# A change to a kernel

A Trainium2 kernel in Tile. Each change is traced through the code before it is run; then its result is given, and at the end why.

## The inputs

From the reference program:

~~~python
D_MODEL = 2048
BATCH = 1
SEQ = 512
DEPTH = 1
HEAD_DIM = 64
RWKV_WIDTH = 3 * D_MODEL // 8
POOL_WIDTH = D_MODEL // 4
SB_WIDTH = D_MODEL - RWKV_WIDTH - POOL_WIDTH
D_MIX = RWKV_WIDTH + POOL_WIDTH + SB_WIDTH
RWKV_HEADS = RWKV_WIDTH // HEAD_DIM
SB_HEADS = SB_WIDTH // HEAD_DIM
DECAY_RANK = 64
ICLR_RANK = 64
POOL_WINDOWS = (2, 4, 8, 16)
POOL_GROUPS = len(POOL_WINDOWS)
POOL_GROUP_WIDTH = POOL_WIDTH // POOL_GROUPS
SB_BLOCK = 128
RMS_EPS = 1e-6
GN_EPS = 64e-5
A_COLS = 4 * RWKV_WIDTH + DECAY_RANK + ICLR_RANK
B_COLS = 2 * POOL_WIDTH
C_COLS = 4 * SB_WIDTH
IN_COLS = A_COLS + B_COLS + C_COLS
kernel_name = "hymba_rwkv7_pool_stickbreak"
_first_inputs = setup_inputs
_narrow_inputs = setup_inputs
~~~

The reference program's inputs, by name, type and shape:

~~~text
x: float32 [1, 512, 2048]
norm_g: float32 [1, 2048]
w_in: float32 [1, 2048, 7296]
mu_a: float32 [1, 3200]
w_up: float32 [1, 64, 768]
w0: float32 [1, 768]
a_up: float32 [1, 64, 768]
a0: float32 [1, 768]
k_k: float32 [1, 768]
k_a: float32 [1, 768]
r_k: float32 [1, 12, 64]
gn_g: float32 [1, 768]
gn_b: float32 [1, 768]
pool_w: float32 [1, 4, 128, 128]
pool_scale: float32 [1, 512]
qn_g: float32 [1, 64]
kn_g: float32 [1, 64]
w_out: float32 [1, 2048, 2048]
~~~

## The kernel

This version passes the check below. Parts that the changes do not touch are left out, as marked.

~~~python
import math
from contextlib import ExitStack, contextmanager
import concourse.bass as bass
import concourse.tile as tile
from concourse import mybir
from concourse._compat import with_exitstack
F32 = mybir.dt.float32
F32R = mybir.dt.float32r
AF = mybir.ActivationFunctionType
ALU = mybir.AluOpType
P = 128
D = 2048
T = 512
HD = 64
C = 64
NC_ = T // C
KT = D // P
NPAIR = 6
NPOOL = 4
WINDOWS = (2, 4, 8, 16)
RMS_EPS = 1e-6
GN_EPS = 64e-5
V_G = 0
V_MU = 16
V_W0 = 41
V_A0 = 47
V_KK = 53
V_KA = 59
V_RK = 65
V_GNG = 71
V_GNB = 77
V_PS = 83
V_QN = 87
V_KN = 88
NV = 89
K_ID = 0
K_ONE = 128
K_STRICT = 256
K_INCL = 320
K_ICNT = 384
K_UNIT = 448
NK = 449
NFIRST = 3
BANKS = {"pj": 2, "g": 3, "c": 2, "y": 1}
MARGIN = 2.5
TIGHT = 0.5
AHEAD = 300
EVACUATE = 25
DL = 4.0
SCAN = 150
TP = 15
def tile_order():
    tiles = [("wdad", 0)]
    for p in range(NPAIR):
        tiles += [("k", p), ("r", p)] if p == 0 else []
        tiles += [("cq", p), ("ck", p), ("cv", p), ("cg", p)]
        tiles += [("k", p + 1), ("r", p + 1)] if p + 1 < NPAIR else []
        tiles += [("v", p), ("ga", p)]
    for g in range(NPOOL):
        tiles += [("pu", g), ("pg", g)]
    return tiles
def tile_column(kind, i):
    rw, dec, pool = 768, 64, 512
    a_cols = 4 * rw + 2 * dec
    base = {
        "r": 0, "k": rw, "v": 2 * rw, "ga": 3 * rw, "wdad": 4 * rw,
        "pu": a_cols, "pg": a_cols + pool,
        "cq": a_cols + 2 * pool, "ck": a_cols + 2 * pool + rw,
        "cv": a_cols + 2 * pool + 2 * rw, "cg": a_cols + 2 * pool + 3 * rw,
    }[kind]
    return base + i * P
TILES = tile_order()
TILE_INDEX = {t: n for n, t in enumerate(TILES)}
MU_TILES = [t for t in TILES if t[0] in ("wdad", "k", "r", "v", "ga")]
MU_INDEX = {t: n for n, t in enumerate(MU_TILES)}
Y_TILE = {("a", i): i for i in range(6)} | {("b", i): 6 + i for i in range(4)} | {("c", i): 10 + i for i in range(6)}
Y_ORDER = [0, 1, 2, 3, 4, 10, 11, 12, 13, 14, 6, 7, 8, 9, 5, 15]
class Pace:
    def __init__(self):
        self.now = 0.0
        self.ready = {}
        self.read = {}
        self.busy = {"dve": [], "act": [], "pool": []}
        self.slots = {}
        self.queue = 0.0
        self.urgent = False
    @staticmethod
    def key(a):
        return a.tensor.name if hasattr(a, "tensor") else a.name
    @staticmethod
    def free(a):
        n = 1
        for e in a.shape[1:]:
            n *= e
        return n
    def place(self, eng, at, cost):
        q = self.busy[eng]
        i, t = 0, at
        for i, (b, e) in enumerate(q):
            if e <= t:
# ... lines 101 to 123 left out
    def record(self, eng, f, out, ins):
        at = self.now
        for a in ins:
            at = max(at, self.ready.get(self.key(a), 0.0))
        if self.urgent:
            end = at + 0.9 + self.cost(eng, f, out, ins)
        else:
            end = self.place(eng, at, self.cost(eng, f, out, ins))
        self.ready[self.key(out)] = end + 0.12
        for a in ins:
            k = self.key(a)
            self.read[k] = max(self.read.get(k, 0.0), end)
    def matmul(self, out, lhsT, rhs):
        n = self.free(rhs)
        m = self.free(lhsT)
        if rhs.dtype == F32R:
            c = max(n / 2400.0 + 0.010, 0.19 * m / 128)
        else:
            c = max(4 * max(n, 64) / 2400.0, 0.214 if m > 64 else 0.1) * (0.6 if m <= 64 or rhs.shape[0] <= 64 else 1.0)
        self.now += c + 0.004
        self.ready[self.key(out)] = self.now + 0.28
    def transfer(self, out, src):
        at = max(self.now, self.ready.get(self.key(src), 0.0))
        if at < self.now + 1.0:
            at = self.queue = max(at, self.queue) + 0.45
        self.ready[self.key(out)] = at + DL
    def bank(self, tag, bufs, nm):
        q = self.slots.setdefault(tag, [])
        if len(q) >= bufs:
            q.remove(min(q, key=lambda k: self.read.get(k, 1e9)))
        q.append(nm)
    def bank_at(self, tag, bufs):
        q = self.slots.get(tag, [])
        if len(q) < bufs:
            return 0.0
        return min(self.read.get(k, 1e9) for k in q)
class Timed:
    def __init__(self, engine, eng, pace):
        self.engine, self.eng, self.pace = engine, eng, pace
    def __getattr__(self, f):
        call = getattr(self.engine, f)
        if f == "preload_act_table_set":
            return call
        def issue(*args, **kw):
            aps = [a for a in list(args) + list(kw.values()) if hasattr(a, "shape")]
            out = kw["out"] if "out" in kw else args[0]
            ins = [a for a in aps if a is not out]
            if f != "memset":
                self.pace.record(self.eng, f, out, ins)
            return call(*args, **kw)
        return issue
@with_exitstack
def hybrid_trunk_kernel(ctx: ExitStack, tc: tile.TileContext, x, xT, w_in, w_out, vecs, consts, up_w, pool_w, out):
# ... lines 177 to 180 left out
    def dma(out, in_, queue=nc.sync):
        pace.transfer(out, in_)
        queue.dma_start(out=out, in_=in_)
    cp = ctx.enter_context(tc.tile_pool(name="cp", bufs=1))
    hp = ctx.enter_context(tc.tile_pool(name="hp", bufs=1))
    wp = ctx.enter_context(tc.tile_pool(name="wp", bufs=2))
    yp = ctx.enter_context(tc.tile_pool(name="yp", bufs=1))
    rp = ctx.enter_context(tc.tile_pool(name="rp", bufs=1))
    ap = ctx.enter_context(tc.tile_pool(name="ap", bufs=1))
    tp = ctx.enter_context(tc.tile_pool(name="tp", bufs=TP))
    dr = ctx.enter_context(tc.tile_pool(name="dr", bufs=2, space=bass.MemoryType.DRAM))
    ps = ctx.enter_context(tc.tile_pool(name="ps", bufs=1, space=bass.MemoryType.PSUM))
    uid = [0]
    def name(s):
        uid[0] += 1
        return f"{s}_{uid[0]}"
    TW = T + 16
    def tmpr(s="tr"):
        return tp.tile([P, TW], F32R, tag="t", name=name(s))[:, 0:T]
    def tmp(s="t", cols=T):
        return tp.tile([P, TW], F32, tag="t", name=name(s))[:, 0:cols]
    def bank(tag, s):
        t = ps.tile([P, 512], F32, tag=tag, bufs=BANKS[tag], name=name(s))
        pace.bank(tag, BANKS[tag], Pace.key(t))
        return t
    def pj():
        return bank("pj", "pj")
    def gb(s="g"):
        return bank("g", s)
    def cb(s="c"):
        return bank("c", s)
    vec = cp.tile([P, NV], F32, name="vec")
    dma(out=vec, in_=vecs)
    kon = cp.tile([P, NK], F32, name="kon")
    ident = kon[:, K_ID:K_ID + P]
    bone = kon[:, K_ONE:K_ONE + P]
    strict = kon[:, K_STRICT:K_STRICT + C]
    incl = kon[:, K_INCL:K_INCL + C]
    unit = kon[:, K_UNIT:K_UNIT + 1]
    ones_c = cp.tile([P, P], F32, name="ones_c")
    dve.memset(ones_c, 1.0)
    bone_r = cp.tile([P, P], F32R, name="bone_r")
    bmean_r = cp.tile([P, P], F32R, name="bmean_r")
    fresh = cp.tile([P, T], F32, name="fresh")
    pool.memset(fresh, 1.0)
    pool.memset(fresh[:, 0:T:C], 0.0)
    biases = cp.tile([P, 4], F32, name="biases")
    for i, b in enumerate((RMS_EPS, GN_EPS, -0.5, 0.0)):
        dve.memset(biases[:, i:i + 1], b)
    eps_rms, eps_gn, neg_half = biases[:, 0:1], biases[:, 1:2], biases[:, 2:3]
    nvec = cp.tile([P, 20], F32, name="nvec")
    def load_constants():
        dma(out=kon, in_=consts)
        dve.tensor_copy(out=bone_r, in_=bone)
        dve.tensor_scalar(bmean_r, bone, 1.0 / HD, None, ALU.mult)
        dve.tensor_scalar(nvec[:, 0:12], vec[:, V_W0:V_W0 + 12], -1.0, None, ALU.mult)
        dve.tensor_scalar(nvec[:, 13:19], vec[:, V_KA:V_KA + 6], -1.0, 1.0, ALU.mult, ALU.add)
        dve.tensor_scalar(nvec[:, 12:13], vec[:, V_QN:V_QN + 1], HD ** -0.5, None, ALU.mult)
    amr_flats = [rp.tile([P, NC_ * 4 * C], F32, tag=f"amr{i}", name=f"amr{i}") for i in range(2)]
    amrs = [a.rearrange("p (c a t) -> p c a t", c=NC_, a=4) for a in amr_flats]
    lt_flats = [rp.tile([P, NC_ * 2 * C], F32, tag=f"lt{i}", name=f"lt{i}") for i in range(2)]
    lts = [a.rearrange("p (c h t) -> p c h t", c=NC_, h=2) for a in lt_flats]
    hh = [hp.tile([P, T], F32R, tag=f"hh{k}", name=f"hh{k}") for k in range(KT)]
    hl = [hp.tile([P, T], F32R, tag=f"hl{k}", name=f"hl{k}") for k in range(KT)]
    rstd = cp.tile([P, T], F32, name="rstd")
    xsum = cp.tile([P, 2, 4], F32, name="xsum")
    warm = ps.tile([P, 512], F32, tag="pj", bufs=BANKS["pj"], name="warm")
    for _ in range(11):
        pe.matmul(warm[:, 0:P], ones_c, ones_c, start=True, stop=True)
    xk = []
    raw0 = {}
    KQ = 4
    for pl, tag, parts in ((ap, "q2", 1), (ap, "k2", 1), (ap, "w30", 1), (rp, "bk", 2), (rp, "bkt", 2), (rp, "rx", 2),
                           (rp, "uv", 2), (None, "amr", 3), (ap, "w20", 1), (ap, "w21", 1)):
        if pl is None:
            xt = amr_flats[1][:, 0:parts * T].rearrange("p (k t) -> p k t", k=parts)
        else:
            xt = pl.tile([P, parts, T], F32, tag=tag, bufs=2 if tag in ("bk", "rx") else 1, name=name("x"))
        k = len(xk)
        dma(out=xt, in_=xT[k:k + parts].rearrange("k p t -> p k t"))
        xk += [xt[:, i, :] for i in range(parts)]
        for n in range(NFIRST if len(xk) > 2 else 1):
            j = n if len(xk) > 2 else len(xk) - 1
            kq = 0 if len(xk) < 4 else (len(xk) - 1) // KQ
            if (kq, j) not in raw0:
                raw0[kq, j] = tmp("fr")
                dma(out=raw0[kq, j], in_=w_in[j, :, kq * KQ * P:(kq + 1) * KQ * P])
    def load_h(k):
        g = vec[:, V_G + k:V_G + k + 1]
        act.activation(hh[k], xk[k], AF.Copy, scale=g)
        dve.scalar_tensor_tensor(hl[k], xk[k], g, hh[k].bitcast(F32), ALU.mult, ALU.subtract)
    def row_sums():
        for i in range(8):
            xs = lt_flats[i % 2]
            dma(out=xs, in_=x[(i // 2) * P:(i // 2 + 1) * P, (i % 2) * (D // 2):(i % 2 + 1) * (D // 2)])
            act.activation(xs, xs, AF.Square, accum_out=xsum[:, i % 2, i // 2:i // 2 + 1])
    def newton_rsqrt(ms, eps, bias, t=None):
        y0 = tmp("y0")
        act.activation(y0, ms, AF.Ln, bias=bias)
        act.activation(y0, y0, AF.Exp, scale=-0.5)
        t = tmp("nt") if t is None else t
        act.activation(t, y0, AF.Square)
        dve.scalar_tensor_tensor(t, ms, eps, t, ALU.add, ALU.mult)
        act.activation(t, t, AF.Copy, scale=-0.5, bias=1.5)
        return y0, t
    def emit_rstd():
        rt = cp.tile([P, 3, 4], F32, name="rt")
        ms, y0, t = rt[:, 0, :], rt[:, 1, :], rt[:, 2, :]
        dve.tensor_tensor(ms, xsum[:, 0, :], xsum[:, 1, :], ALU.add)
        dve.tensor_scalar(ms, ms, 1.0 / D, RMS_EPS, ALU.mult, ALU.add)
        act.activation(y0, ms, AF.Ln)
        act.activation(y0, y0, AF.Exp, scale=-0.5)
        dve.tensor_tensor(t, y0, y0, ALU.mult)
        dve.tensor_tensor(t, ms, t, ALU.mult)
        dve.tensor_scalar(t, t, -0.5, 1.5, ALU.mult, ALU.add)
        dve.tensor_tensor(y0, y0, t, ALU.mult)
        dg = tmp("dg")
        for i in range(4):
            dve.tensor_scalar(dg[:, i * P:(i + 1) * P], ident, y0[:, i:i + 1], None, ALU.mult)
        rb = gb("rb")
        pe.matmul(rb, ones_c, dg, start=True, stop=True)
        dve.tensor_copy(out=rstd, in_=rb)
    tasks = []
    def mm(o, lhsT, rhs, start=True, stop=True):
        pe.matmul(o, lhsT, rhs, start=start, stop=stop)
        pace.matmul(o, lhsT, rhs)
    def transpose(o, src):
        pe.transpose(o, src, ident)
        pace.now += 0.11
        pace.ready[Pace.key(o)] = pace.now + 0.28
    def need(*tiles, tag=None, margin=MARGIN):
        def at():
            t = max([pace.ready.get(Pace.key(a), 0.0) for a in tiles] + [0.0])
            return margin + (max(t, pace.bank_at(tag, BANKS[tag])) if tag else t)
        return at
    def need2(*tiles):
        def at():
            q = pace.slots.get("g", [])
            t = max([pace.ready.get(Pace.key(a), 0.0) for a in tiles] + [0.0])
            free = sorted([pace.read.get(k, 1e9) for k in q] + [0.0] * (BANKS["g"] - len(q)))
            return MARGIN + max(t, free[1])
        return at
    @contextmanager
    def urgent():
        with tc.high_priority(offset=SCAN):
            pace.urgent = True
            yield
            pace.urgent = False
    def soon(*tiles):
        return need(*tiles, margin=-1.5)
    def spawn(gen):
        tasks.append([gen, lambda: 0.0])
    def pump(force=False):
        for t in list(tasks):
            while t in tasks and (force or t[1]() <= pace.now):
                try:
                    t[1] = next(t[0])
                except StopIteration:
                    tasks.remove(t)
                    break
                if t[1] is None:
                    t[1] = lambda: 0.0
                    break
    got = {}
    def split(src):
        h = tmpr("sh")[:, 0:src.shape[-1]]
        l = tmpr("sl")[:, 0:src.shape[-1]]
        act.copy(out=h, in_=src)
        dve.tensor_tensor(l, src, h.bitcast(F32), ALU.subtract)
        return h, l
    def block_sum(o, blocks, parts):
        mm(o, blocks, parts[0], True, False)
        mm(o, blocks, parts[1], False, True)
    HK = KT // 2
    def split_weights(src):
        raw = wp.tile([P, HK * P], F32, tag="raw", bufs=2, name=name("raw"))
        dma(out=raw, in_=src)
        wh = wp.tile([P, HK * P], F32R, tag="wh", name=name("wh"))
        wl = wp.tile([P, HK * P], F32R, tag="wl", name=name("wl"))
        act.copy(out=wh, in_=raw)
        dve.tensor_tensor(wl, raw, wh.bitcast(F32), ALU.subtract)
        return wh, wl
    def three(out_ps, ah, al, bh, bl, first, last):
        mm(out_ps, ah, bh, first, False)
        pump()
        mm(out_ps, ah, bl, False, False)
        pump()
        mm(out_ps, al, bh, False, last)
        pump()
    stream = []
    for n in range(NFIRST, len(TILES)):
        for half in range(2):
# ... lines 373 to 378 left out
    def fetch(i):
        if i < len(stream) and i not in fetched:
            with tc.high_priority(offset=AHEAD if i > 1 else 60):
                fetched[i] = split_weights(stream[i])
    def weights(i):
        fetch(i)
        fetch(i + 1)
        return fetched.pop(i)
    def project(n):
        o = pj()
        for half in range(2):
            wh, wl = weights(2 * (n - NFIRST) + half)
            for j in range(HK):
                k = half * HK + j
                sl = slice(j * P, (j + 1) * P)
                three(o, wh[:, sl], wl[:, sl], hh[k], hl[k], k == 0, k == KT - 1)
        return o
    def scaled(o):
        u = tmp("u")
        with tc.high_priority(offset=EVACUATE):
            dve.tensor_tensor(u, o, rstd, ALU.mult)
        return u
    def shifted(o, n, dst=None):
        mu = vec[:, V_MU + MU_INDEX[TILES[n]]:V_MU + MU_INDEX[TILES[n]] + 1]
        u = tmp("u", T + 1)
        pool.memset(u[:, 0:1], 0.0)
        with tc.high_priority(offset=EVACUATE):
            dve.tensor_tensor(u[:, 1:], o, rstd, ALU.mult)
        d = tmp("d")
        pool.tensor_tensor(d, u[:, :T], u[:, 1:], ALU.subtract)
        s = dst if dst is not None else d
        dve.scalar_tensor_tensor(s, d, mu, u[:, 1:], ALU.mult, ALU.add)
        return s
    def sigmoid(src, bias=None, post=None):
        e = tmp("e")
        if bias is None:
            act.activation(e, src, AF.Exp, scale=-1.0)
        else:
            act.activation(e, src, AF.Exp, scale=-1.0, bias=bias)
        pool.tensor_scalar(e, e, 1e18, None, ALU.min)
        act.activation(e, e, AF.Ln, bias=1.0)
        if post is None:
            act.activation(e, e, AF.Exp, scale=-1.0)
        else:
            act.activation(e, e, AF.Exp, scale=-1.0, bias=post)
        return e
    yt = {}
    yd = {}
    def ytile(branch, i):
        n = Y_TILE[(branch, i)]
        yt[n] = yp.tile([P, T], F32, tag=f"y{branch}{i % 2}", name=f"y{n}")
        return yt[n]
    def put_away(branch, i):
        n = Y_TILE[(branch, i)]
        if n not in Y_ORDER[-2:]:
            yd[n] = dr.tile([P, T], F32, tag=f"y{n}", bufs=1, name=f"yd{n}")
            dma(out=yd[n], in_=yt.pop(n))
    def scratch(tag, s):
        return yp.tile([P, T], F32, tag=tag, name=name(s))
    def silu_into(dst, src):
        s = sigmoid(src)
        pool.tensor_tensor(dst, src, s, ALU.mult)
    wd2 = cp.tile([P, T], F32R, name="wd2")
    ad2 = cp.tile([P, T], F32R, name="ad2")
    lo, hi = slice(0, HD), slice(HD, P)
    quad = ((0, lo, hi), (1, hi, lo))
    B = 32
    def rwkv(p):
        col = lambda v: vec[:, v + p:v + p + 1]
        amr_flat, amr, lt = amr_flats[p % 2], amrs[p % 2], lts[p % 2]
        while ("k", p) not in got or (p > 0 and not done.get(("mid", p - 1))):
            yield None
        ks = got.pop(("k", p))
        up = tmp("up", 2 * P)
        dma(out=up, in_=up_w[p])
        uph, upl = split(up)
        sq = tmp("sq")
        act.activation(sq, ks, AF.Square, scale=col(V_KK))
        sqp = split(sq)
        yield need(uph, upl, wd2, tag="g")
        dec = gb("dec")
        mm(dec, uph[:, 0:P], wd2, True, False)
        mm(dec, upl[:, 0:P], wd2, False, True)
        lam = sigmoid(dec, bias=nvec[:, p:p + 1], post=neg_half)
        yield need(ad2, tag="g")
        av = gb("av")
        mm(av, uph[:, P:2 * P], ad2, True, False)
        mm(av, upl[:, P:2 * P], ad2, False, True)
        a = sigmoid(av, bias=nvec[:, 6 + p:7 + p])
        yield need(*sqp, tag="g")
        ss = gb("ss")
        block_sum(ss, bone_r, sqp)
        rn = sq
# ... lines 472 to 475 left out
        c = tmp("c")
        dve.tensor_tensor_scan(c, fresh, lam, 0.0, ALU.mult, ALU.add)
        e = tmp("E", NC_ * (C + 1)).rearrange("p (c t) -> p c t", c=NC_)
        pool.memset(e[:, :, 0:1], 1.0)
        c3 = c.rearrange("p (c t) -> p c t", t=C)
        act.activation(e[:, :, 1:], c3, AF.Exp, scale=-1.0)
# ... lines 482 to 484 left out
        ec = rp.tile([P, NC_], F32, tag="ec", bufs=2, name=name("ec"))
        pool.tensor_copy(out=ec, in_=e[:, :, C])
        yield soon(rn)
        kkn = rn
# ... lines 489 to 491 left out
        dve.tensor_tensor(ba, kkn, a, ALU.mult)
        ba3 = ba.rearrange("p (c t) -> p c t", t=C)
        kp = a
        act.activation(a, a, AF.Identity, scale=col(V_KA), bias=nvec[:, 13 + p:14 + p])
        dve.tensor_tensor(kp, a, ks, ALU.mult)
        kp3 = kp.rearrange("p (c t) -> p c t", t=C)
        while p > 1 and not done.get(("rwkv", p - 2)):
            yield None
        bk = rp.tile([P, NC_, 2, C], F32, tag="bk", bufs=2, name=name("bk"))
        for h, s, other in quad:
            dve.scalar_tensor_tensor(bk[s, :, h, :], ba3[s], -1.0, ei3[s], ALU.mult, ALU.mult)
            dve.tensor_tensor(bk[s, :, 1 - h, :], kp3[s], ei3[s], ALU.mult)
            dve.tensor_tensor(amr[s, :, h, :], kk3[s], e[s, :, 0:C], ALU.mult)
        while ("r", p) not in got:
            yield None
        rs = got.pop(("r", p))
        r3 = rs.rearrange("p (c t) -> p c t", t=C)
        dve.tensor_tensor(amr[lo, :, 2, :], r3[lo], e[lo, :, 1:], ALU.mult)
        pool.tensor_tensor(amr[hi, :, 3, :], r3[hi], e[hi, :, 1:], ALU.mult)
        m1 = tmp("m1")
        bv = scratch(f"bv{p % 2}", "bv")
        dve.scalar_tensor_tensor(m1, rs, col(V_RK), kp, ALU.mult, ALU.mult)
        yield soon(rs)
        rx = rp.tile([P, NC_, 2, C], F32, tag="rx", bufs=2, name=name("rx"))
        ms = strict.rearrange("p (o t) -> p o t", o=1)
        mi = incl.rearrange("p (o t) -> p o t", o=1)
        for half in range(2):
            cs = slice(4 * half, 4 * half + 4)
            yield need2(*([amr_flat, bk] if half == 0 else []))
            gs = [gb("gm"), gb("gm")]
            for j in range(4):
                cc = 4 * half + j
                for h, s, other in quad:
                    mm(gs[h][:, j * P:(j + 1) * P], bk[s, cc, :, :], amr[s, cc, h:4:2, :])
            for h, s, other in quad:
                g4 = gs[h].rearrange("p (c a t) -> p c a t", c=4, a=2)
                dve.tensor_tensor(lt[s, cs, h, :], g4[s, :, 0, :], ms[s].to_broadcast([HD, 4, C]), ALU.mult)
                dve.tensor_tensor(amr[other, cs, h, :], g4[other, :, 0, :], ms[other].to_broadcast([HD, 4, C]), ALU.mult)
                dve.tensor_tensor(rx[:, cs, h, :], g4[:, :, 1, :], mi.to_broadcast([P, 4, C]), ALU.mult)
        s1 = dr.tile([32, B, B], F32, tag="s1", name=name("s1"))
        s2 = dr.tile([32, B, B], F32, tag="s2", name=name("s2"))
        s1v = s1.rearrange("(c h b) s t -> s c h b t", h=2, b=2)
        s2v = s2.rearrange("(c h b) s t -> s c h b t", h=2, b=2)
        for h in range(2):
            for b in range(2):
                r0 = h * HD + b * B
                dma(out=s1v[:, :, h, b, :], in_=lt[r0:r0 + B, :, h, b * B:(b + 1) * B])
        m1p = split(m1)
        yield need(*m1p, tag="g")
        bn = gb("bn")
        block_sum(bn, bone_r, m1p)
        act.copy(out=bv, in_=bn)
        nblk = rp.tile([P, B, B], F32, tag="bk", bufs=2, name=name("nblk"))
        xblk = tmp("xblk", 8 * B).rearrange("p (i t) -> p i t", t=B)
        s1r = s1.rearrange("k (i g) t -> g k i t", g=4)
        s2r = s2.rearrange("k (i g) t -> g k i t", g=4)
        for r in range(4):
            dma(out=nblk[r * B:(r + 1) * B], in_=s1)
        dma(out=xblk, in_=s1r)
        yield soon(xblk)
        pr = tmp("pr")
        for j in range(1, B - 1):
            m = B - 1 - j
            ni = (j + 3) // 4
            prv = pr[:, :ni * m].rearrange("p (s t) -> p s t", t=m)
            dve.tensor_tensor(prv, xblk[:, 0:ni, j:j + 1].to_broadcast([P, ni, m]),
                              nblk[:, j:j + 1, j + 1:B].to_broadcast([P, ni, m]), ALU.mult)
            dve.tensor_tensor(xblk[:, 0:ni, j + 1:B], xblk[:, 0:ni, j + 1:B], prv, ALU.add)
            if j % 6 == 0:
                yield soon(xblk)
        for r in range(4):
            dve.memset(xblk.rearrange("p i t -> p (i t)")[r * B:(r + 1) * B, r:8 * B:B + 4], 1.0)
        dma(out=s2r, in_=xblk)
        for h in range(2):
            for b in range(2):
                r0 = h * HD + b * B
                dma(out=lt[r0:r0 + B, :, h, b * B:(b + 1) * B], in_=s2v[:, :, h, b, :])
        yield soon(lt)
        xt = tmp("xt", NC_ * B)
        xt3 = xt.rearrange("p (c t) -> p c t", t=B)
        for h in range(2):
            dve.transpose(xt3[h * HD:h * HD + B], lt[h * HD:h * HD + B, :, h, 0:B])
        yield need(xt, tag="g")
        q1 = gb("q1")
        w1 = tmp("w1", NC_ * B)
        for cc in range(NC_):
            for h in range(2):
                r0 = h * HD
                mm(q1[r0 + B:r0 + 2 * B, cc * B:(cc + 1) * B], lt[r0:r0 + B, cc, h, B:C], xt3[r0:r0 + B, cc, :])
        for h in range(2):
            r0 = h * HD + B
            dve.tensor_copy(out=w1[r0:r0 + B, :], in_=q1[r0:r0 + B, :NC_ * B])
        yield need(w1, tag="g")
        q2 = gb("q2")
        for cc in range(NC_):
            for h in range(2):
                r0 = h * HD
                mm(q2[r0:r0 + B, cc * B:(cc + 1) * B], w1[r0 + B:r0 + C, cc * B:(cc + 1) * B], lt[r0 + B:r0 + C, cc, h, B:C])
        for h in range(2):
            r0 = h * HD
            dve.tensor_copy(out=lt[r0:r0 + B, :, h, B:C], in_=q2[r0:r0 + B, :NC_ * B].rearrange("p (c t) -> p c t", t=B))
        done[("mid", p)] = True
        while p > 0 and not done.get(("rwkv", p - 1)):
            yield None
        bkt = rp.tile([P, NC_, P], F32, tag="bkt", name=name("bkt"))
        for half in range(2):
            yield need(bk, tag="g")
            tr = gb("tr")
            for j in range(4):
                transpose(tr[:, j * P:(j + 1) * P], bk[:, 4 * half + j, :, :])
            act.copy(out=bkt[:, 4 * half:4 * half + 4, :], in_=tr.rearrange("p (c t) -> p c t", c=4))
        while ("v", p) not in got:
            yield None
        vs = got.pop(("v", p))
        dve.tensor_tensor(bv, bv, vs, ALU.mult)
        uv = rp.tile([P, NC_, 2, C], F32, tag="uv", name=name("uv"))
        yield need(vs, tag="g")
        vt = gb("vt")
        for j in range(4):
            transpose(vt[:, j * P:(j + 1) * P], vs[:, j * P:(j + 1) * P])
        vt4 = vt.rearrange("p (c h v) -> p c h v", c=4, h=2)
        for h, dst in ((0, hi), (1, lo)):
            for par, src in ((0, lo), (1, hi)):
                act.copy(out=uv[dst, par::2, h, :], in_=vt4[src, :, h, :])
        y = scratch("yc", "yc")
        for h, s, o in quad:
            pool.memset(uv[s, 0, h, :], 0.0)
        for cc in range(NC_):
            last = cc + 1 == NC_
            yield need(amr_flat, uv, tag="c", margin=TIGHT)
            wus = cb("wus")
            wps, ups, sps = wus[:, 0:P], wus[:, P:P + C], wus[:, 2 * P:3 * P]
            mm(wps, amr[:, cc, 0:2, :], uv[:, cc, :, :])
            wsb = rp.tile([P, C], F32, tag="wsb", bufs=2, name=name("wsb"))
            with urgent():
                dve.tensor_copy(out=wsb[lo, :], in_=wps[lo, 0:C])
                dve.tensor_copy(out=wsb[hi, :], in_=wps[hi, C:P])
                if not last:
                    se = rp.tile([P, C], F32, tag="se", bufs=2, name=name("se"))
                    for h, s, o in quad:
                        pool.tensor_scalar(se[s, :], uv[s, cc, h, :], ec[s, cc:cc + 1], None, ALU.mult)
            yield need(wsb, lt, tag="y" if cc % 4 == 0 else None, margin=TIGHT)
            mm(ups, lt[:, cc, :, :], wsb)
            if cc % 4 == 0:
                ybank = bank("y", "y")
            yps = ybank[:, (cc % 4) * P:(cc % 4 + 1) * P]
            mm(yps, uv[:, cc, :, :], amr[:, cc, 2:4, :], True, False)
            with urgent():
                dve.tensor_copy(out=uv[lo, cc, 0, :], in_=ups[lo, :])
                dve.tensor_copy(out=uv[hi, cc, 1, :], in_=ups[hi, :])
            yield need(uv, margin=TIGHT + 0.1)
            if not last:
                mm(sps, bkt[:, cc, :], uv[:, cc, :, :])
                with urgent():
                    for h, s, o in quad:
                        dve.scalar_tensor_tensor(uv[s, cc + 1, h, :], sps[s, h * C:(h + 1) * C], ec[s, cc:cc + 1], se[s, :], ALU.mult, ALU.add)
            mm(yps, uv[:, cc, :, :], rx[:, cc, :, :], False, True)
            if cc % 4 == 3:
                y4 = ybank.rearrange("p (c h t) -> p c h t", c=4, h=2)
                yo = y[:, (cc - 3) * C:(cc + 1) * C].rearrange("p (c t) -> p c t", t=C)
                for h, s, o in quad:
                    act.copy(out=yo[s], in_=y4[s, :, h, :])
        done[("rwkv", p)] = True
        yp2 = split(y)
        yield need(*yp2, tag="g")
        mu = gb("mu")
        block_sum(mu, bmean_r, yp2)
        dve.tensor_tensor(y, y, mu, ALU.subtract)
        sq = tmp("sq")
        act.activation(sq, y, AF.Square)
        sqp = split(sq)
        yield need(*sqp, tag="g")
        var = gb("var")
        block_sum(var, bmean_r, sqp)
        act.activation(sq, var, AF.Ln, bias=eps_gn)
        act.activation(sq, sq, AF.Exp, scale=-0.5)
        dve.scalar_tensor_tensor(y, y, col(V_GNG), sq, ALU.mult, ALU.mult)
        dve.scalar_tensor_tensor(y, y, col(V_GNB), bv, ALU.add, ALU.add)
        gate = yt[Y_TILE[("a", p)]]
        dve.tensor_tensor(gate, y, gate, ALU.mult)
        put_away("a", p)
        done[("gn", p)] = True
    def attention(p):
        qk = []
        for kind, gain, slot in (("cq", nvec[:, 12:13], "aq"), ("ck", vec[:, V_KN:V_KN + 1], "ak")):
            while (kind, p) not in got:
                yield None
            raw = got.pop((kind, p))
            dst = scratch(slot, kind)
            sq = tmp("qs")
            act.activation(sq, raw, AF.Square)
            sqp = split(sq)
            yield need(*sqp, tag="g")
            ms = gb("qm")
            block_sum(ms, bmean_r, sqp)
            y0, t = newton_rsqrt(ms, RMS_EPS, eps_rms, sq)
# ... lines 688 to 690 left out
        q, k = qk
        yield need(q, k)
        kr = tmpr("kr")
        act.copy(out=kr, in_=k)
        klo = tmpr("klo")
        dve.tensor_tensor(klo, k, kr.bitcast(F32), ALU.subtract)
        head = []
        for h in range(2):
            s = slice(h * HD, (h + 1) * HD)
            other = hi if h == 0 else lo
            q2 = ap.tile([P, T], F32R, tag="q2", name=name("q2"))
            k2 = ap.tile([P, T], F32R, tag="k2", name=name("k2"))
# ... lines 703 to 706 left out
            kl2 = ap.tile([P, T], F32R, tag="kl2", name=name("kl2"))
# ... lines 708 to 710 left out
            for segs, width in ((((3, 0),), 512), (((2, 0), (0, 384)), 512), (((1, 0),), 256)):
# ... lines 712 to 720 left out
                w = ap.tile([P, width], F32, tag=f"w{segs[0][0]}{h}", name=name("w"))
                act.copy(out=w, in_=z[:, 0:width])
                pool.affine_select(out=diag(w), in_=diag(w), pattern=pat, compare_op=ALU.is_gt, fill=-1e5, base=0, channel_multiplier=1)
                n = ap.tile([P, 512], F32, tag="n", bufs=2, name=name("n"))[:, 0:width]
                m = ap.tile([P, 512], F32, tag="m", bufs=1, name=name("m"))[:, 0:width]
# ... lines 726 to 739 left out
            if h == 0:
# ... lines 741 to 744 left out
                vt = ap.tile([P, 4, P], F32, tag="vt", name=name("vt"))
# ... lines 746 to 750 left out
        for js, width in (((0,), 512), ((1, 3), 512), ((2,), 256)):
            parts = []
            for h in range(2):
# ... lines 754 to 763 left out
                wt = ap.tile([P, T], F32, tag=home, name=name("wt"))[:, 0:width] if home else tmp("wt", width)
# ... lines 765 to 778 left out
    def pooling(g):
# ... lines 780 to 786 left out
        span = 1
        while span < win:
            nxt = tmp("psum", 16 + T)
            pool.memset(nxt[:, 0:16], 0.0)
            dve.tensor_tensor(nxt[:, 16:], cur[:, 16:], cur[:, 16 - span:16 + T - span], ALU.add)
            cur = nxt
            span *= 2
        d = tmp("pd")
        dve.scalar_tensor_tensor(d, cur[:, 16:], 1.0 / win, u[:, 16:], ALU.mult, ALU.subtract)
        edge = tp.tile([P, 16], F32, tag="edge", bufs=1, name=name("edge"))
        dve.tensor_tensor(edge[:, 0:win], cur[:, 16:16 + win], kon[:, K_ICNT + g * 16:K_ICNT + g * 16 + win], ALU.mult)
        dve.tensor_tensor(d[:, 0:win], edge[:, 0:win], u[:, 16:16 + win], ALU.subtract)
        while ("pg", g) not in got:
            yield None
        yield need(d, pw, tag="g")
        o = gb("po")
        mm(o, pw, d)
        y = yt[Y_TILE[("b", g)]] = got.pop(("pg", g))
        dve.scalar_tensor_tensor(y, o, vec[:, V_PS + g:V_PS + g + 1], y, ALU.mult, ALU.mult)
        put_away("b", g)
        done[("pool", g)] = True
    done = {}
    act.preload_act_table_set("natural_log_exp_and_others")
    def finish(n, o):
        kind, i = TILES[n]
        if kind == "wdad":
            wa = shifted(o, n)
            th = act.activation(wa[lo, :], wa[lo, :], AF.Tanh)
            with tc.issue_after(th.ins):
                act.preload_act_table_set("natural_log_exp_and_others")
            act.copy(out=wd2[lo, :], in_=wa[lo, :])
            dve.tensor_tensor(wd2[hi, :], wa[lo, :], wd2[lo, :].bitcast(F32), ALU.subtract)
            act.copy(out=ad2[hi, :], in_=wa[hi, :])
            dve.tensor_tensor(ad2[lo, :], wa[hi, :], ad2[hi, :].bitcast(F32), ALU.subtract)
        elif kind in ("k", "r", "v"):
            got[(kind, i)] = shifted(o, n)
        elif kind == "ga":
            silu_into(ytile("a", i), shifted(o, n))
        elif kind in ("cq", "ck", "cv"):
            got[(kind, i)] = scaled(o)
        elif kind == "cg":
            silu_into(ytile("c", i), scaled(o))
            got[(kind, i)] = True
        elif kind == "pu":
            u = tmp("pu", 16 + T)
            pool.memset(u[:, 0:16], 0.0)
            dve.tensor_tensor(u[:, 16:], o, rstd, ALU.mult)
            got[(kind, i)] = u
        else:
            u = scaled(o)
            silu_into(u, u)
            got[(kind, i)] = u
    spare = [rp.tile([P, 2, T], F32R, tag=t, bufs=2, name=name("first")) for t in ("bk", "rx")]
    def first_home(i):
        if i < 4:
            return spare[i // 2][:, i % 2, :]
        return yp.tile([P, T], F32R, tag=("ya0", "ya1", "yc0", "yc1", "aq", "ak", "bv0", "bv1")[i - 4], name=name("first"))
    first = [bank(("c", "c", "y")[n], "first") for n in range(NFIRST)]
    for kq in range(KT // KQ):
        parts = []
        for j in range(KQ):
            load_h(kq * KQ + j)
            if j < NFIRST:
                raw = raw0[kq, j]
                fh, fl = (first_home(6 * (kq % 2) + 2 * j + i) for i in range(2))
                act.copy(out=fh, in_=raw)
                dve.tensor_tensor(fl, raw, fh.bitcast(F32), ALU.subtract)
                parts.append((fh, fl))
        for j in range(KQ):
            k = kq * KQ + j
            for n in range(NFIRST):
                sl = slice(j * P, (j + 1) * P)
                three(first[n], parts[n][0][:, sl], parts[n][1][:, sl], hh[k], hl[k], k == 0, k == KT - 1)
    load_constants()
    with tc.high_priority(offset=100):
        row_sums()
    for h, s, other in quad:
        for i in range(2):
            pool.memset(amrs[i][other, :, 2 + h, :], 0.0)
            pool.memset(lts[i][s, :, 1 - h, :], 0.0)
    def begin():
        yield need(xsum, tag="g")
        emit_rstd()
        for n in range(NFIRST):
            finish(n, first[n])
    spawn(begin())
    for p in range(NPAIR):
        spawn(rwkv(p))
        spawn(attention(p))
    for g in range(NPOOL):
        spawn(pooling(g))
    ready = {n: ({"a": "gn", "b": "pool", "c": "att"}[br], i) for (br, i), n in Y_TILE.items()}
    yin = {}
    def load_y(i):
        if i < KT and i not in yin:
            n = Y_ORDER[i]
            while not done.get(ready[n]):
                pump(True)
            if n in yd:
                yin[i] = tmp("yin")
                dma(out=yin[i], in_=yd[n])
            else:
                yin[i] = yt[n]
    for n in range(NFIRST, len(TILES)):
# ... lines 891 to 895 left out
    def split_y(i):
        for a in range(i, min(i + 5, KT - 2) if i < KT - 2 else KT):
            load_y(a)
        k = Y_ORDER[i]
        yh[k] = hp.tile([P, T], F32R, tag=f"hh{i}", name=f"yh{k}")
        yl[k] = hp.tile([P, T], F32R, tag=f"hl{i}", name=f"yl{k}")
        with tc.high_priority(offset=SCAN if i < 8 else 0):
            act.copy(out=yh[k], in_=yin[i])
            dve.tensor_tensor(yl[k], yin[i], yh[k].bitcast(F32), ALU.subtract)
    tags = ("pj", "pj", "g", "g", "g", "c", "c", "y")
    used = 0
    for nb in range(4):
# ... lines 908 to 911 left out
        for i2 in range(KT // 2):
# ... lines 913 to 916 left out
            for tb in range(4):
                ts_ = slice(tb * P, (tb + 1) * P)
                for i in (2 * i2, 2 * i2 + 1):
                    k = Y_ORDER[i]
                    sl = slice((i % 2) * 512, (i % 2) * 512 + 512)
                    three(accs[tb], yh[k][:, ts_], yl[k][:, ts_], wh[:, sl], wl[:, sl], i == 0, i == KT - 1)
        for tb in range(4):
# ... lines 924 to 927 left out
def _pack(inputs):
# ... lines 929 to 940 left out
    vecs = np.zeros((P, NV), x.dtype)
    def put(at, v):
        v = np.asarray(v).reshape(-1, P)
        vecs[:, at:at + v.shape[0]] = v.T
# ... lines 945 to 956 left out
    put(V_QN, np.tile(f["qn_g"][0], 2))
    put(V_KN, np.tile(f["kn_g"][0], 2))
# ... lines 959 to 968 left out
    ups = np.stack([np.tile(f[n][0], (2, 1)).reshape(P, NPAIR, P) for n in ("w_up", "a_up")], axis=2)
# ... lines 970 to 974 left out
def kernel(**inputs):
# ... lines 976 to 981 left out
    for n, a in arrays.items():
        args[n] = nc.dram_tensor(f"in_{n}", a.shape, mybir.dt.from_np(a.dtype), kind="ExternalInput").ap()
    out = nc.dram_tensor("out_0", (T, D), F32, kind="ExternalOutput").ap()
# ... lines 985 to 989 left out
~~~

## The check

Each version is built for the chip and then run in the instruction-level simulator with its race detector on. The run must end, and the outputs must be finite and agree with the reference within bounds. A version can fail by a data race, a semaphore race, a deadlock, NaN or inf, wrong values, a read of memory that it has not written, or a refusal by the build. The simulator fills memory that was never written with NaN and refuses most reads of bytes that still belong to an earlier tile. Tile gives a tile its slot at its first write; tiles of one tag take their slots in the order in which the code first writes them, while other ready work may be reordered; a deadlock over slots is found when the kernel is built.

## Change 1, to the kernel above

~~~diff
--- before.py
+++ after.py
@@ -43,12 +43,12 @@
 NFIRST = 3
 BANKS = {"pj": 2, "g": 3, "c": 2, "y": 1}
 MARGIN = 2.5
-TIGHT = 0.5
+TIGHT = 0.8
 AHEAD = 300
 EVACUATE = 25
 DL = 4.0
 SCAN = 150
-TP = 15
+TP = 16
 def tile_order():
     tiles = [("wdad", 0)]
     for p in range(NPAIR):
@@ -236,8 +236,8 @@
         dve.tensor_scalar(nvec[:, 0:12], vec[:, V_W0:V_W0 + 12], -1.0, None, ALU.mult)
         dve.tensor_scalar(nvec[:, 13:19], vec[:, V_KA:V_KA + 6], -1.0, 1.0, ALU.mult, ALU.add)
         dve.tensor_scalar(nvec[:, 12:13], vec[:, V_QN:V_QN + 1], HD ** -0.5, None, ALU.mult)
-    amr_flats = [rp.tile([P, NC_ * 4 * C], F32, tag=f"amr{i}", name=f"amr{i}") for i in range(2)]
-    amrs = [a.rearrange("p (c a t) -> p c a t", c=NC_, a=4) for a in amr_flats]
+    amr_flat = rp.tile([P, NC_ * 4 * C], F32, tag="amr", name="amr")
+    amr = amr_flat.rearrange("p (c a t) -> p c a t", c=NC_, a=4)
     lt_flats = [rp.tile([P, NC_ * 2 * C], F32, tag=f"lt{i}", name=f"lt{i}") for i in range(2)]
     lts = [a.rearrange("p (c h t) -> p c h t", c=NC_, h=2) for a in lt_flats]
     hh = [hp.tile([P, T], F32R, tag=f"hh{k}", name=f"hh{k}") for k in range(KT)]
@@ -250,12 +250,12 @@
     xk = []
     raw0 = {}
     KQ = 4
-    for pl, tag, parts in ((ap, "q2", 1), (ap, "k2", 1), (ap, "w30", 1), (rp, "bk", 2), (rp, "bkt", 2), (rp, "rx", 2),
+    for pl, tag, parts in ((ap, "q2", 1), (ap, "k2", 1), (ap, "w30", 1), (rp, "bk", 2), (rp, "bx", 4),
                            (rp, "uv", 2), (None, "amr", 3), (ap, "w20", 1), (ap, "w21", 1)):
         if pl is None:
-            xt = amr_flats[1][:, 0:parts * T].rearrange("p (k t) -> p k t", k=parts)
+            xt = amr_flat[:, 0:parts * T].rearrange("p (k t) -> p k t", k=parts)
         else:
-            xt = pl.tile([P, parts, T], F32, tag=tag, bufs=2 if tag in ("bk", "rx") else 1, name=name("x"))
+            xt = pl.tile([P, parts, T], F32, tag=tag, bufs=2 if tag in ("bk", "bx") else 1, name=name("x"))
         k = len(xk)
         dma(out=xt, in_=xT[k:k + parts].rearrange("k p t -> p k t"))
         xk += [xt[:, i, :] for i in range(parts)]
@@ -445,8 +445,8 @@
     B = 32
     def rwkv(p):
         col = lambda v: vec[:, v + p:v + p + 1]
-        amr_flat, amr, lt = amr_flats[p % 2], amrs[p % 2], lts[p % 2]
-        while ("k", p) not in got or (p > 0 and not done.get(("mid", p - 1))):
+        lt = lts[p % 2]
+        while ("k", p) not in got or (p > 0 and not done.get(("inv", p - 1))):
             yield None
         ks = got.pop(("k", p))
         up = tmp("up", 2 * P)
@@ -495,7 +495,7 @@
         act.activation(a, a, AF.Identity, scale=col(V_KA), bias=nvec[:, 13 + p:14 + p])
         dve.tensor_tensor(kp, a, ks, ALU.mult)
         kp3 = kp.rearrange("p (c t) -> p c t", t=C)
-        while p > 1 and not done.get(("rwkv", p - 2)):
+        while (p > 0 and not done.get(("mid", p - 1))) or (p > 1 and not done.get(("rwkv", p - 2))):
             yield None
         bk = rp.tile([P, NC_, 2, C], F32, tag="bk", bufs=2, name=name("bk"))
         for h, s, other in quad:
@@ -506,13 +506,12 @@
             yield None
         rs = got.pop(("r", p))
         r3 = rs.rearrange("p (c t) -> p c t", t=C)
-        dve.tensor_tensor(amr[lo, :, 2, :], r3[lo], e[lo, :, 1:], ALU.mult)
-        pool.tensor_tensor(amr[hi, :, 3, :], r3[hi], e[hi, :, 1:], ALU.mult)
+        dve.tensor_tensor(amr[:, :, 3, :], r3, e[:, :, 1:], ALU.mult)
         m1 = tmp("m1")
         bv = scratch(f"bv{p % 2}", "bv")
         dve.scalar_tensor_tensor(m1, rs, col(V_RK), kp, ALU.mult, ALU.mult)
         yield soon(rs)
-        rx = rp.tile([P, NC_, 2, C], F32, tag="rx", bufs=2, name=name("rx"))
+        bx = rp.tile([P, NC_, 2, 2, C], F32, tag="bx", bufs=2, name=name("bx"))
         ms = strict.rearrange("p (o t) -> p o t", o=1)
         mi = incl.rearrange("p (o t) -> p o t", o=1)
         for half in range(2):
@@ -522,12 +521,12 @@
             for j in range(4):
                 cc = 4 * half + j
                 for h, s, other in quad:
-                    mm(gs[h][:, j * P:(j + 1) * P], bk[s, cc, :, :], amr[s, cc, h:4:2, :])
+                    mm(gs[h][:, j * P:(j + 1) * P], bk[s, cc, :, :], amr[s, cc, h:4:3 - h, :])
             for h, s, other in quad:
                 g4 = gs[h].rearrange("p (c a t) -> p c a t", c=4, a=2)
                 dve.tensor_tensor(lt[s, cs, h, :], g4[s, :, 0, :], ms[s].to_broadcast([HD, 4, C]), ALU.mult)
                 dve.tensor_tensor(amr[other, cs, h, :], g4[other, :, 0, :], ms[other].to_broadcast([HD, 4, C]), ALU.mult)
-                dve.tensor_tensor(rx[:, cs, h, :], g4[:, :, 1, :], mi.to_broadcast([P, 4, C]), ALU.mult)
+                dve.tensor_tensor(bx[:, cs, 1, h, :], g4[:, :, 1, :], mi.to_broadcast([P, 4, C]), ALU.mult)
         s1 = dr.tile([32, B, B], F32, tag="s1", name=name("s1"))
         s2 = dr.tile([32, B, B], F32, tag="s2", name=name("s2"))
         s1v = s1.rearrange("(c h b) s t -> s c h b t", h=2, b=2)
@@ -536,6 +535,12 @@
             for b in range(2):
                 r0 = h * HD + b * B
                 dma(out=s1v[:, :, h, b, :], in_=lt[r0:r0 + B, :, h, b * B:(b + 1) * B])
+        for half in range(2):
+            yield need(bk, tag="g")
+            tr = gb("tr")
+            for j in range(4):
+                transpose(tr[:, j * P:(j + 1) * P], bk[:, 4 * half + j, :, :])
+            act.copy(out=bx[:, 4 * half:4 * half + 4, 0, :, :], in_=tr.rearrange("p (c h t) -> p c h t", c=4, h=2))
         m1p = split(m1)
         yield need(*m1p, tag="g")
         bn = gb("bn")
@@ -548,6 +553,13 @@
         for r in range(4):
             dma(out=nblk[r * B:(r + 1) * B], in_=s1)
         dma(out=xblk, in_=s1r)
+        amt = rp.tile([P, NC_, P], F32, tag="bk", bufs=2, name=name("amt"))
+        for half in range(2):
+            yield need(amr_flat, tag="g")
+            tr = gb("at")
+            for j in range(4):
+                transpose(tr[:, j * P:(j + 1) * P], amr[:, 4 * half + j, 0:2, :])
+            act.copy(out=amt[:, 4 * half:4 * half + 4, :], in_=tr.rearrange("p (c t) -> p c t", c=4))
         yield soon(xblk)
         pr = tmp("pr")
         for j in range(1, B - 1):
@@ -567,6 +579,7 @@
                 r0 = h * HD + b * B
                 dma(out=lt[r0:r0 + B, :, h, b * B:(b + 1) * B], in_=s2v[:, :, h, b, :])
         yield soon(lt)
+        done[("inv", p)] = True
         xt = tmp("xt", NC_ * B)
         xt3 = xt.rearrange("p (c t) -> p c t", t=B)
         for h in range(2):
@@ -590,16 +603,29 @@
         for h in range(2):
             r0 = h * HD
             dve.tensor_copy(out=lt[r0:r0 + B, :, h, B:C], in_=q2[r0:r0 + B, :NC_ * B].rearrange("p (c t) -> p c t", t=B))
+        amx = rp.tile([P, NC_, P], F32, tag="bk", bufs=2, name=name("amx"))
+        for half in range(2):
+            yield need(lt, amt, tag="g")
+            g = gb("am")
+            for j in range(4):
+                cc = 4 * half + j
+                mm(g[:, j * P:(j + 1) * P], lt[:, cc, :, :], amt[:, cc, :])
+            act.copy(out=amx[:, 4 * half:4 * half + 4, :], in_=g.rearrange("p (c t) -> p c t", c=4))
+        for half in range(2):
+            cs = slice(4 * half, 4 * half + 4)
+            yield need2(amx, bx)
+            gs = [gb("gh"), gb("gh")]
+            for j in range(4):
+                cc = 4 * half + j
+                for h, s, other in quad:
+                    mm(gs[h][:, j * P:(j + 1) * P], amx[s, cc, :], bx[s, cc, :, h, :])
+            for h, s, other in quad:
+                g4 = gs[h].rearrange("p (c a t) -> p c a t", c=4, a=2)
+                dve.tensor_tensor(bx[other, cs, :, h, :], g4[other], bx[other, cs, :, h, :], ALU.add)
+                dve.tensor_tensor(bx[s, cs, :, h, :], g4[s], amr[s, cs, 2:4, :], ALU.add)
         done[("mid", p)] = True
         while p > 0 and not done.get(("rwkv", p - 1)):
             yield None
-        bkt = rp.tile([P, NC_, P], F32, tag="bkt", name=name("bkt"))
-        for half in range(2):
-            yield need(bk, tag="g")
-            tr = gb("tr")
-            for j in range(4):
-                transpose(tr[:, j * P:(j + 1) * P], bk[:, 4 * half + j, :, :])
-            act.copy(out=bkt[:, 4 * half:4 * half + 4, :], in_=tr.rearrange("p (c t) -> p c t", c=4))
         while ("v", p) not in got:
             yield None
         vs = got.pop(("v", p))
@@ -618,34 +644,16 @@
             pool.memset(uv[s, 0, h, :], 0.0)
         for cc in range(NC_):
             last = cc + 1 == NC_
-            yield need(amr_flat, uv, tag="c", margin=TIGHT)
-            wus = cb("wus")
-            wps, ups, sps = wus[:, 0:P], wus[:, P:P + C], wus[:, 2 * P:3 * P]
-            mm(wps, amr[:, cc, 0:2, :], uv[:, cc, :, :])
-            wsb = rp.tile([P, C], F32, tag="wsb", bufs=2, name=name("wsb"))
-            with urgent():
-                dve.tensor_copy(out=wsb[lo, :], in_=wps[lo, 0:C])
-                dve.tensor_copy(out=wsb[hi, :], in_=wps[hi, C:P])
-                if not last:
-                    se = rp.tile([P, C], F32, tag="se", bufs=2, name=name("se"))
+            yield need(bx, uv, tag="c" if not last else "y", margin=TIGHT)
+            if not last:
+                sps = cb("s")
+                mm(sps[:, 0:P], bx[:, cc, 0, :, :], uv[:, cc, :, :])
+                with urgent():
                     for h, s, o in quad:
-                        pool.tensor_scalar(se[s, :], uv[s, cc, h, :], ec[s, cc:cc + 1], None, ALU.mult)
-            yield need(wsb, lt, tag="y" if cc % 4 == 0 else None, margin=TIGHT)
-            mm(ups, lt[:, cc, :, :], wsb)
+                        dve.tensor_scalar(uv[s, cc + 1, h, :], sps[s, h * C:(h + 1) * C], ec[s, cc:cc + 1], None, ALU.mult)
             if cc % 4 == 0:
                 ybank = bank("y", "y")
-            yps = ybank[:, (cc % 4) * P:(cc % 4 + 1) * P]
-            mm(yps, uv[:, cc, :, :], amr[:, cc, 2:4, :], True, False)
-            with urgent():
-                dve.tensor_copy(out=uv[lo, cc, 0, :], in_=ups[lo, :])
-                dve.tensor_copy(out=uv[hi, cc, 1, :], in_=ups[hi, :])
-            yield need(uv, margin=TIGHT + 0.1)
-            if not last:
-                mm(sps, bkt[:, cc, :], uv[:, cc, :, :])
-                with urgent():
-                    for h, s, o in quad:
-                        dve.scalar_tensor_tensor(uv[s, cc + 1, h, :], sps[s, h * C:(h + 1) * C], ec[s, cc:cc + 1], se[s, :], ALU.mult, ALU.add)
-            mm(yps, uv[:, cc, :, :], rx[:, cc, :, :], False, True)
+            mm(ybank[:, (cc % 4) * P:(cc % 4 + 1) * P], uv[:, cc, :, :], bx[:, cc, 1, :, :])
             if cc % 4 == 3:
                 y4 = ybank.rearrange("p (c h t) -> p c h t", c=4, h=2)
                 yo = y[:, (cc - 3) * C:(cc + 1) * C].rearrange("p (c t) -> p c t", t=C)
@@ -836,7 +844,7 @@
             u = scaled(o)
             silu_into(u, u)
             got[(kind, i)] = u
-    spare = [rp.tile([P, 2, T], F32R, tag=t, bufs=2, name=name("first")) for t in ("bk", "rx")]
+    spare = [rp.tile([P, 2, T], F32R, tag=t, bufs=2, name=name("first")) for t in ("bk",)] + [rp.tile([P, 4, T], F32R, tag="bx", bufs=2, name=name("first"))]
     def first_home(i):
         if i < 4:
             return spare[i // 2][:, i % 2, :]
@@ -862,8 +870,9 @@
         row_sums()
     for h, s, other in quad:
         for i in range(2):
-            pool.memset(amrs[i][other, :, 2 + h, :], 0.0)
             pool.memset(lts[i][s, :, 1 - h, :], 0.0)
+        one = ident[s, h * C:(h + 1) * C].rearrange("p (o t) -> p o t", o=1)
+        pool.tensor_copy(out=amr[s, :, 2, :], in_=one.to_broadcast([C, NC_, C]))
     def begin():
         yield need(xsum, tag="g")
         emit_rstd()
~~~

### Trace

1. The hunks, in order.
   - `TIGHT` becomes 0.8 and `TP` 16.
   - Two `amr` buffers become one. The x staging uses tag `bx` with 4 parts.
   - `rwkv` starts on `inv` and waits for `mid` before `bk`.
   - `amr` slice 3 holds r for both heads, and slice 2 an identity.
   - `rx` and `bkt` merge into `bx`. The `bk` transposes move up.
   - `amt` and `amx` are new on tag `bk`. A product pass updates `bx`.
   - The chunk loop loses `wsb`, `se` and the u write, and its `need` calls change tags.
   - `spare` uses `bx`, and the zero fills of `amr` go.

2. Space per partition. `amr` loses 8192 B, `bkt` 4096 B, `rx` 8192 B, and `wsb` plus `se` 1024 B. `bx` adds 2 x 8192 = 16384 B, and one `t` slot adds 528 x 4 = 2112 B. The net is -5008 B, so the layout shrinks.

3. Staging. The parts sum to 1+1+1+2+4+2+3+1+1 = 16. After each tile `len(xk)` is 1, 2, 3, 5, 9, 11, 14, 15, 16, so kq takes 0, 0, 0, 1, 2, 2, 3, 3, 3. All twelve `raw0` keys exist. `spare[1]` is indexed only at 0 and 1 of its 4 parts.

4. Gram slices. For h=0 `h:4:3 - h` is 0:4:3, giving 0 and 3; for h=1 it is 1:4:2, giving 1 and 3. Slice 3 is written on all 128 partitions by `dve.tensor_tensor(amr[:, :, 3, :], r3, e[:, :, 1:], ALU.mult)`. Each product has 128 columns, four per bank. The operands match.

5. Is the new algebra the old recurrence? Before, u = X^T A^T [S; v], with A = `amr[:, cc, h]` and X the `lt` block. The new state is ec (B_s^T u + B_o^T v + S). `amt` is the transpose of A, and `mm(..., lt[:, cc, :, :], amt[:, cc, :])` gives (A X)^T on rows s, because the off-diagonal `lt` blocks are zeroed. `amx[s]` against `bx[s, cc, :, h, :]` gives A X B_s for both the state and output parts. The other rows add B_o. Rows s add `amr[s, cs, 2:4, :]`, which is identity and r. The result has the right rows and columns, and ec still multiplies the state.

6. Is the update of `bx` in place safe? The products for four chunks and both heads are issued before the adds, and the adds of head h touch only index h. A DVE add has one PSUM input and one SBUF input. The Trainium skill's PSUM page allows at most one tensor input from PSUM, so this is legal.

7. Are the identity bytes written first? `load_constants()` fills `kon` before `pool.tensor_copy(out=amr[s, :, 2, :], ...)`; both operands are SBUF, legal for GpSimd. Staged x in `amr_flat` is read by `load_h` earlier. Later writes to `amr` hit slices 0, 1 and 3 only, so slice 2 persists.

8. Tag `bk`, two slots, trip p: `bk`, `nblk`, `amt`, `amx`. `bk` is last read by the moved transposes, before `amt`. `nblk` ends with the inversion, before `amx`. `bk(p+1)` is written after `mid(p)`, when `amx(p)` has been read. No cycle arises. The single `amr` is covered by the same `mid` wait. `bx(p)` follows `rwkv(p-2)`, which matches its two slots.

9. Tag `c` now holds only `s`, and `y` is claimed at cc 0 and 4. Each 128-column region of `ybank` is one closed product, so the clearing of bits leaves earlier data intact.

10. When does the generator resume? The new line is `yield need(bx, uv, tag="c" if not last else "y", margin=TIGHT)`. The removed line asked for `y` only at `cc % 4 == 0`, just before `bank("y", "y")`. At cc=7 the `y` list holds one name, the bank claimed at cc=4. `bank_at` finds `len(q) < bufs` false (1 < 1) and returns `self.read.get(k, 1e9)`.

11. Has that bank a read time by then? Reads are recorded only by engine calls. The first one on this bank is `act.copy(out=yo[s], in_=y4[s, :, h, :])` under `cc % 4 == 3`, after the yield at cc=7. The value is therefore 1e9, for every p. `pump` runs the task only if `force or t[1]() <= pace.now`, and `pace.now` grows by fractions per product. An unforced `pump()` never passes cc=7.

12. What forces it? The printed forced call is in `load_y`: `while not done.get(ready[n]): pump(True)`. The body of the projection loop is left out, so a forced call there cannot be excluded. The calls inside `three` are unforced.

13. Consequence without a forced call in the loop. `rwkv(0)` stops before its last output product. `rwkv(1)` stops at `rwkv(0)`, and `rwkv(2)` stops before its `bk`. Projections go on, filling `got` with r2, v1, k3, r3, v2 and later tiles, each in a `t` slot. `rwkv(2)` also holds k, e and kp. Pairs 3 to 5 add more k, r and v, which exceeds 16 slots. The reads that would free them are written after further first writes on the same tag.

14. The gates agree. `ytile("a", 2)` uses tag `ya0`, still held by the gate of pair 0. Its last read, `dve.tensor_tensor(gate, y, gate, ALU.mult)`, sits behind the stalled yield. The tail's `split(y)` takes `t` slots later in code order than the projected tiles that fill them. Those tiles wait for consumers that are later still, which closes a cycle over slots.

15. Weighing. The values, space and operand rules hold on the printed lines. The stall at cc=7 is certain in the emission model. Whether it becomes a slot cycle depends on the unseen loop body: a forced pump there, early enough, would let the kernel through. The printed lines point to the build finding a deadlock over the `t` and `ya0` slots, with moderate confidence.

Verdict before the run: it deadlocks (chance of passing: 42 in 100).

### Result

The version deadlocked.

~~~text
DeadlockException: Deadlock detected!
Tile y2_3416 (needed by I-3428, InstTensorTensor from kernel.py::173) is waiting for a slot of tag 'ya0' of pool 'yp' (bufs=1); all of that tag's slots are held by y0_1384.
Tile y3_4173 (needed by I-4185, InstTensorTensor from kernel.py::173) is waiting for a slot of tag 'ya1' of pool 'yp' (bufs=1); all of that tag's slots are held by y1_2478.
Tile sl_702_4266 (needed by I-4268, InstTensorTensor from kernel.py::173) is waiting for a slot of tag 't' of pool 'tp' (bufs=16); all of that tag's slots are held by d_358_2230, d_380_2373, d_504_3119, d_521_3219, d_536_3314, d_556_3420, d_633_3876, d_650_3976, d_665_4071, d_685_4177, e_446_2755, e_557_3423, e_686_4180, qs_700_4263, sh_701_4265, u_694_4252.
Tile pj_723_4416 (needed by I-4423, InstMatmult from kernel.py::305) is waiting for a slot of tag 'pj' of pool 'ps' (bufs=2); all of that tag's slots are held by pj_695_4254, pj_709_4335.
Tile wh_733_4462 (needed by I-4464, InstTensorCopy from kernel.py::173) is waiting for a slot of tag 'wh' of pool 'wp' (bufs=2); all of that tag's slots are held by wh_718_4375, wh_725_4419.
Tile raw_749_4563 (needed by I-4564, InstDMACopy from kernel.py::183) is waiting for a slot of tag 'raw' of pool 'wp' (bufs=2); all of that tag's slots are held by raw_732_4460, raw_742_4514.
If the tiles on a line above must be live at the same time, raise bufs= for their tag or give some of them another tag.
  line 994, in kernel: with tile.TileContext(nc) as tc:
~~~

## Trying a fix

Steps 10 to 14 found it: `y0_1384` and `y1_2478` keep `ya0` and `ya1` from `y2_3416` and `y3_4173`, and all 16 `t` slots fill. The last chunk claims no bank, so its `need` must name none; no other printed `need` waits on its own unread bank.

~~~diff
--- before.py
+++ after.py
@@ -645,5 +645,5 @@
         for cc in range(NC_):
             last = cc + 1 == NC_
-            yield need(bx, uv, tag="c" if not last else "y", margin=TIGHT)
+            yield need(bx, uv, tag="c" if not last else None, margin=TIGHT)
             if not last:
                 sps = cb("s")
~~~

At cc=7 the estimate now rests on `bx` and `uv`, both finite, so an unforced `pump()` can emit the last product, the copies out of `ybank` and the gate's release. No tile or byte is added. The remaining risk is slots of `t`: starting on `inv` lets `rwkv(p+1)` hold its temporaries while pair p still writes `xt` and `w1`, and 16 must cover both. The values follow the old recurrence, so passing is likely. Chance of passing: 80 in 100.

The patched version passed the check.

The pass confirms that the request for `y` at cc=7 set off the deadlock, and that `t`, with 16 slots, suffices. The patch cures the fault and keeps the merged algebra. It leaves `y` unpaced: the old test before the claim at `cc % 4 == 0`, which could be restored at cc=0 and cc=4, stays lost, so the product may be emitted before the time at which the pace model has the bank free. Tile still makes its first write wait for the slot. The patched version was not run on a chip.

## Why change 1 failed

A wait on a bank tag must not depend on a read that is emitted only after that wait. The rule comes from the code: `bank_at` answers 1e9 while every name in a full list lacks a recorded read, and `pump` then resumes the task only by force. Before the change, `y` was asked for only at `cc % 4 == 0`, just before `bank("y", "y")`, when the earlier bank's copies had already been emitted.

On a chip. The build stops while the instructions are being ordered, so no program exists and nothing reaches a chip.

The trace in hindsight. The trace's verdict was right. Steps 10 and 11 decided it and hold: the bank from cc=4 has no recorded read, so the value is 1e9.

Step 2 is false: "The net is -5008 B". 21504 B go and 16384 + 2112 = 18496 B come, a net of -3008 B.

Step 9 is false: "Tag `c` now holds only `s`". `first` and the output tags also use `c`.

Step 14 is false in "Its last read": after `dve.tensor_tensor(gate, y, gate, ALU.mult)` the gate of pair 0 is read once more, by the DMA in `put_away("a", p)`. Both reads lie behind the stalled yield, so the conclusion stands.

Step 13 is false in "`rwkv(2)` also holds k, e": k is last read by `dve.tensor_tensor(kp, a, ks, ALU.mult)`, before the wait in front of `bk`; that e is named `E`, and no `E_` tile is among the 16 holders. "Pairs 3 to 5 add more" overreaches: the wait on `t` came with no later gate than y3 named.

Steps 12 and 13 rested on the left-out projection loop. The message settles that doubt: no forced call came early enough.

To carry over. When a generator's wait condition gains a bank tag, check whether the tag's list can then be full of banks whose first reads are all emitted only after the wait, as with a generator that already holds the only bank. If so, the wait can end only by a forced call.
